# A change to a kernel

A Trainium2 kernel in Tile for eight cores. Each change is traced through the code before it is run; then its result is given, and at the end why.

## The inputs

From the reference program:

~~~python
D_MODEL = 2048
BATCH = 1
SEQ = 256
DEPTH = 2
D_A = D_MODEL // 2
A_HEAD = 128
A_HEADS = D_A // A_HEAD
A_CHUNK = 128
D_B = D_MODEL // 2
B_GROUPS = 4
B_GROUP = D_B // B_GROUPS
B_WINDOWS = (2, 4, 8, 16)
D_C = D_MODEL
C_HEAD = 128
C_HEADS = D_C // C_HEAD
C_CHUNK = 64
D_FF = 5632
CONV_W = 3
N_EVEN = (DEPTH + 1) // 2
N_ODD = DEPTH // 2
ALPHA = (2 * DEPTH) ** 0.25
BETA = (8 * DEPTH) ** -0.25
LN_EPS = 1e-5
kernel_name = 'hybrid_gmlp_pool_hgrn2_convffn_deepnorm'
_first_inputs = setup_float32
_narrow_inputs = setup_float32
~~~

The reference program's inputs, by name, type and shape, before any split over the cores:

~~~text
x: bfloat16 [1, 256, 2048]
ev_w_in: bfloat16 [1, 2048, 3072]
ev_ln_v_g: bfloat16 [1, 1024]
ev_ln_v_b: bfloat16 [1, 1024]
ev_w_s: bfloat16 [1, 8, 128, 128]
ev_b_s: bfloat16 [1, 8, 128]
ev_w_pool: bfloat16 [1, 4, 256, 256]
ev_pool_scale: bfloat16 [1, 1024]
ev_w_out: bfloat16 [1, 2048, 2048]
od_w_in: bfloat16 [1, 2048, 8192]
od_norm_g: bfloat16 [1, 2048]
od_w_out: bfloat16 [1, 2048, 2048]
lb_param: bfloat16 [2, 2048]
ffn_w_up: bfloat16 [2, 2048, 11264]
ffn_conv_w: bfloat16 [2, 3, 11264]
ffn_conv_b: bfloat16 [2, 11264]
ffn_w_down: bfloat16 [2, 5632, 2048]
ln1_g: bfloat16 [2, 2048]
ln1_b: bfloat16 [2, 2048]
ln2_g: bfloat16 [2, 2048]
ln2_b: bfloat16 [2, 2048]
~~~

## The kernel

This version passes the check below.

~~~python
import numpy as np
import ml_dtypes
import concourse.bass as bass
import concourse.tile as tile
import concourse.bass_isa as bass_isa
from concourse import mybir
from concourse.masks import make_identity
BF = mybir.dt.bfloat16
F32 = mybir.dt.float32
I32 = mybir.dt.int32
ALU = mybir.AluOpType
AF = mybir.ActivationFunctionType
AX = mybir.AxisListType
ET = mybir.EngineType
ALL = ("core_a", "core_b", "hbm")
T = 256
D = 2048
FF = 5632
FC = FF // 8
KT = D // 128
EPS = 1e-5
ALPHA = 4 ** 0.25
MAGIC = float(0x5F3759DF)
def input_shard_spec():
    return {
        "ev_w_out": (None, ALL, None),
        "od_norm_g": (None, ALL),
        "od_w_out": (None, ALL, None),
        "lb_param": (None, ALL),
        "ffn_w_down": (None, ALL, None),
    }
def _pool_tables():
    band = np.zeros((4, 128, 3, 128), np.float32)
    rcnt = np.zeros((8, T), np.float32)
    t = np.arange(T)
    for g in range(4):
        win = 2 ** (g + 1)
        cnt = np.minimum(t + 1, win).astype(np.float32)
        rcnt[4 + g] = 1.0 / cnt
        full = ((t[:, None] <= t[None, :]) & (t[:, None] > t[None, :] - win)).astype(np.float32)
        full -= np.diag(cnt)
        band[g, :, 0] = full[:128, :128]
        band[g, :, 1] = full[:128, 128:]
        band[g, :, 2] = full[128:, 128:]
    return band.astype(ml_dtypes.bfloat16), rcnt
def kernel(tc, ins, outs):
    nc = tc.nc
    out = outs[0][0]
    band_np, rcnt_np = _pool_tables()
    band_d = nc.inline_tensor(band_np, name="pool_band")
    mask_d = nc.inline_tensor(np.array([[1.0, 0.0]] * 4 + [[0.0, 1.0]] * 4, np.float32), name="role_mask")
    rone_d = nc.inline_tensor(np.array([[1.0] * 128] * 4 + [[0.0] * 128] * 4, ml_dtypes.bfloat16), name="role_row")
    rcnt_d = nc.inline_tensor(rcnt_np, name="pool_rcnt")
    sync = mybir.DependencyInfo(mybir.DependencyClass.Sync, mybir.DependencyReason.DATA)
    from contextlib import ExitStack
    es = ExitStack()
    with es:
        cst = es.enter_context(tc.sbuf_pool(name="cst", bufs=1))
        wgt = es.enter_context(tc.sbuf_pool(name="wgt", bufs=1))
        act = es.enter_context(tc.sbuf_pool(name="act", bufs=1))
        tmp = es.enter_context(tc.sbuf_pool(name="tmp", bufs=2))
        ps = es.enter_context(tc.psum_pool(name="ps", bufs=3))
        es.enter_context(tc.manual_schedule(engines={ET.PE, ET.SP, ET.Activation, ET.DVE, ET.Pool}))
        HT = range(2)
        xg = [act.tile([128, 8, 256], BF, name=f"xg{h}") for h in HT]
        recv = [act.tile([128, 8, 256], BF, name=f"recv{h}") for h in HT]
        send = [act.tile([128, 8, KT, 16], BF, name=f"send{h}") for h in HT]
        stg = act.tile([128, 8, 4], F32, name="stg")
        xres = [act.tile([128, KT, 16], F32, name=f"xres{h}") for h in HT]
        cc = es.enter_context(tc.collective(
            replica_groups=[list(range(8))],
            shared_outs=[xg[0][:], xg[1][:], recv[0][:], recv[1][:], stg[:]],
            sems=20))
        sem_iter = iter(cc.sems)
        chain = []
        small = []
        queue = []
        last = {}
        def pump(n, after=None):
            for _ in range(n):
                if queue:
                    queue.pop(0)(after)
                    after = None
        def wdma(out_ap, in_ap, depth=2):
            queue.append(lambda after: wdma_now(out_ap, in_ap, depth, after))
        def wdma_now(out_ap, in_ap, depth=2, after=None):
            d = nc.sync.dma_start(out=out_ap, in_=in_ap)
            if after is not None:
                tc.add_manual_dep(d.ins, after.ins.name, sync, reason="an exchange first")
            if depth and len(chain) >= depth:
                tc.add_manual_dep(d.ins, chain[-depth].ins.name, sync, reason="few loads in flight")
            chain.append(d)
            for _ in range(1):
                if small:
                    small.pop(0)()
            return d
        ev = es.enter_context(ExitStack())
        evp = ev.enter_context(tc.sbuf_pool(name="evp", bufs=1))
        zb = cst.tile([128, 512], BF, name="zb")
        nc.vector.memset(zb[:], 0.0)
        def keep_warm(n):
            p = ps.tile([128, 512], F32, tag="out", bufs=2, name="p_warm")
            for _ in range(n):
                nc.tensor.matmul(p[:], zb[:, 0:128], zb[:], start=True, stop=True)
        keep_warm(8)
        warm = cst.tile([128, 1], F32, name="warm")
        nc.vector.memset(warm[:], 0.0)
        nc.scalar.activation(warm[:], warm[:], AF.Gelu_apprx_tanh)
        xs = []
        for h in HT:
            t = evp.tile([128, D], BF, name=f"xs{h}")
            nc.sync.dma_start(out=t[:], in_=ins["x"][0][128 * h:128 * h + 128, :])
            xs.append(t)
        pid = nc.sync.partition_id()
        p4 = pid % 4
        w2 = evp.tile([128, KT, 256], BF, name="w2")
        w1 = evp.tile([128, KT, 256], BF, name="w1")
        def ev_in(t, base, kq, n=8):
            return nc.sync.dma_start(
                out=t[:, n * kq:n * kq + n, :],
                in_=ins["ev_w_in"][0][128 * n * kq:128 * n * (kq + 1), bass.ds(base, 256)]
                .rearrange("(k p) c -> p k c", p=128))
        for kh in range(2):
            ev_in(w2, pid * 256 + 1024, kh)
        rows1 = evp.tile([128, 128], BF, name="rows1")
        for i, nme in enumerate(("ln1_g", "ln1_b", "ln2_g", "ln2_b")):
            nc.scalar.dma_start(out=rows1[32 * i:32 * i + 32, :], in_=ins[nme].rearrange("l (t c) -> (l t) c", c=128))
        wsr = evp.tile([128, 2, 128], BF, name="wsr")
        nc.sync.dma_start(out=wsr[:], in_=ins["ev_w_s"][0][bass.ds(p4 * 2, 2)].rearrange("h t s -> t h s"))
        band = evp.tile([128, 3, 128], BF, name="band")
        nc.sync.dma_start(out=band[:], in_=band_d[bass.ds(p4, 1)].rearrange("o p a c -> p (o a) c"))
        role = evp.tile([128, 2], F32, name="role")
        nc.sync.dma_start(out=role[:], in_=mask_d[bass.ds(pid, 1), :].broadcast_to([128, 2]))
        pscol = evp.tile([128, 2], BF, name="pscol")
        nc.sync.dma_start(out=pscol[:], in_=ins["ev_pool_scale"][0, bass.ds(p4 * 256, 256)]
                          .rearrange("(t c) -> c t", c=128))
        vgb = evp.tile([128, 2, 256], BF, name="vgb")
        nc.sync.dma_start(out=vgb[:, 0, :], in_=ins["ev_ln_v_g"][:, bass.ds(p4 * 256, 256)].broadcast_to([128, 256]))
        nc.sync.dma_start(out=vgb[:, 1, :], in_=ins["ev_ln_v_b"][:, bass.ds(p4 * 256, 256)].broadcast_to([128, 256]))
        rcnt = evp.tile([128, T], F32, name="rcnt")
        nc.sync.dma_start(out=rcnt[:], in_=rcnt_d[bass.ds(pid, 1), :].broadcast_to([128, T]))
        ev_in(w1, p4 * 256, 0)
        ev_in(w1, p4 * 256, 2, 4)
        wpool = evp.tile([128, 2, 256], BF, name="wpool")
        nc.sync.dma_start(out=wpool[:], in_=ins["ev_w_pool"][0][bass.ds(p4, 1)]
                          .rearrange("o (k p) d -> p (o k) d", p=128))
        bsr = evp.tile([128, 256], BF, name="bsr")
        rone = evp.tile([128, 128], BF, name="rone")
        nc.gpsimd.memset(bsr[:], 0.0)
        nc.gpsimd.memset(rone[:], 0.0)
        nc.sync.dma_start(out=bsr[0:1, :], in_=ins["ev_b_s"][0][bass.ds(p4 * 2, 2), :].rearrange("(o h) t -> o (h t)", o=1))
        nc.sync.dma_start(out=rone[0:1, :], in_=rone_d[bass.ds(pid, 1), :])
        rows2 = evp.tile([128, 128], BF, name="rows2")
        nc.vector.memset(rows2[:], 0.0)
        cw, cb = ins["ffn_conv_w"], ins["ffn_conv_b"]
        CWROW, CBROW = {}, {}
        at = 0
        for i, base in ((0, 0), (1, FF)):
            for t0, nt, c0 in ((0, 2, 0), (2, 3, 320)):
                CWROW[i, t0] = (at, nt)
                small.append(lambda at=at, nt=nt, c0=c0, base=base: nc.sync.dma_start(
                    out=rows2[at:at + 6 * nt, :],
                    in_=cw[:, :, bass.ds(pid * FC + base + c0, nt * 128)].rearrange("l j (t c) -> (l j) t c", c=128)))
                at += 6 * nt
        for i, base in ((0, 0), (1, FF)):
            for t0, nt, c0 in ((0, 2, 0), (2, 3, 320)):
                CBROW[i, t0] = (at, nt)
                small.append(lambda at=at, nt=nt, c0=c0, base=base: nc.sync.dma_start(
                    out=rows2[at:at + 2 * nt, :],
                    in_=cb[:, bass.ds(pid * FC + base + c0, nt * 128)].rearrange("l (t c) -> l t c", c=128)))
                at += 2 * nt
        assert at == 80
        for i, base in ((0, 0), (1, FF)):
            small.append(lambda i=i, base=base: nc.sync.dma_start(
                out=rows2[80:86, 64 * i:64 * i + 64],
                in_=cw[:, :, bass.ds(pid * FC + base + 256, 64)].rearrange("l j c -> (l j) c")))
            small.append(lambda i=i, base=base: nc.sync.dma_start(
                out=rows2[86:88, 64 * i:64 * i + 64], in_=cb[:, bass.ds(pid * FC + base + 256, 64)]))
        small.append(lambda: nc.sync.dma_start(
            out=rows2[88:92, :], in_=ins["lb_param"].rearrange("l (t c) -> (l t) c", c=128)))
        ngb = cst.tile([128, 256], BF, name="ngb")
        small.append(lambda: nc.sync.dma_start(out=ngb[:], in_=ins["od_norm_g"][:, :].broadcast_to([128, 256])))
        ta = wgt.tile([128, KT, 768], BF, name="ta")
        tb = wgt.tile([128, KT, 640], BF, name="tb")
        wdn = wgt.tile([128, 6, D], BF, name="wdn")
        def load_up(l):
            w = ins["ffn_w_up"][l]
            nk = 4 if l == 0 else 8
            n = KT // nk
            for t, o, cn, base, c0 in ((ta, 0, 320, 0, 0), (tb, 0, 256, FF, 0),
                                       (ta, 320, 448, FF, 256), (tb, 256, 384, 0, 320)):
                for kh in range(nk):
                    wdma(t[:, n * kh:n * kh + n, o:o + cn],
                         w[128 * n * kh:128 * n * (kh + 1), bass.ds(pid * FC + base + c0, cn)]
                         .rearrange("(k p) c -> p k c", p=128), depth=3 - l)
        def load_down(l):
            w = ins["ffn_w_down"][l]
            nq = 2 + 2 * l
            for q in range(nq):
                c = slice(D // nq * q, D // nq * (q + 1))
                wdma(wdn[:, 0:2, c], w[0:256, c].rearrange("(k p) c -> p k c", p=128), depth=3 - l)
                wdma(wdn[64:128, 5, c], w[256:320, c], depth=3 - l)
                wdma(wdn[:, 2:5, c], w[320:704, c].rearrange("(k p) c -> p k c", p=128), depth=3 - l)
        ident = cst.tile([128, 128], BF, name="ident")
        make_identity(nc, ident[:])
        upper = cst.tile([128, 128], BF, name="upper")
        nc.gpsimd.memset(upper[:], 1.0)
        nc.gpsimd.affine_select(out=upper[:], in_=upper[:], pattern=[[1, 128]], compare_op=ALU.is_ge,
                                fill=0.0, base=0, channel_multiplier=-1)
        bmask = cst.tile([128, 128], BF, name="bmask")
        nc.vector.tensor_copy(out=bmask[:], in_=upper[:])
        nc.vector.memset(bmask[0:64, 64:128], 0.0)
        zeros = cst.tile([128, 64], F32, name="zeros")
        nc.vector.memset(zeros[:], 0.0)
        actT = [act.tile([128, 6, 128], BF, name=f"actT{h}") for h in HT]
        for h in HT:
            nc.gpsimd.memset(actT[h][0:64, 5, :], 0.0)
        hs = act.tile([128, 11, 2 + T], F32, name="hs")
        nc.vector.memset(hs[:, :, 0:2], 0.0)
        wpar = cst.tile([128, 1], F32, name="wpar")
        nc.gpsimd.memset(wpar[:], 0.0)
        nc.gpsimd.partition_all_reduce(wpar[:], wpar[:], 128, bass_isa.ReduceOp.add)
        nc.gpsimd.memset(wdn[0:64, 5, :], 0.0)
        def newton16(x, tag):
            n = x.shape[-1]
            yi = tmp.tile([128, n], I32, name="nw_i" + tag)
            nc.vector.tensor_scalar(out=yi[:], in0=x.bitcast(I32), scalar1=-0.5, scalar2=MAGIC,
                                    op0=ALU.mult, op1=ALU.add)
            yield
            y = yi[:].bitcast(F32)
            for c in (-3.0, -12.0):
                t = tmp.tile([128, n], F32, name="nw_t" + tag)
                nc.vector.tensor_tensor(out=t[:], in0=y, in1=y, op=ALU.mult)
                yield
                nc.vector.tensor_tensor(out=t[:], in0=t[:], in1=x, op=ALU.mult)
                yield
                z = tmp.tile([128, n], F32, name="nw_z" + tag)
                nc.vector.scalar_tensor_tensor(out=z[:], in0=t[:], scalar=c, in1=y, op0=ALU.add, op1=ALU.mult)
                yield
                y = z[:]
            return z
        def drain(g):
            while True:
                try:
                    next(g)
                except StopIteration as e:
                    return e.value
        def drive(main, side, n):
            while True:
                try:
                    next(main)
                except StopIteration as e:
                    return e.value
                for _ in range(n):
                    next(side, None)
        def bc_t(col):
            return col.rearrange("p (c o) -> p c o", o=1).broadcast_to([128, KT, 16])
        def bc_c(row):
            return row.rearrange("p (o t) -> p o t", o=1).broadcast_to([128, KT, 16])
        def reduce_scatter(h):
            sem = next(sem_iter)
            n = cc.remote_dma_broadcast_einops(
                recv[h][:], send[h][:].rearrange("p s c t -> p s (c t)"), remote_sem=sem,
                rearrange="R p S f -> S p R f")
            cc.wait_inc(sem, n, acquire=[recv[h][:]])
        def layer_norm(h, gcol, bcol, pe, rows=False):
            r = recv[h]
            s = tmp.tile([128, KT, 16], F32, name="ln_s", bufs=2)
            sf = s[:].rearrange("p c t -> p (c t)")
            if pe:
                part = ps.tile([128, 256], F32, tag="m", name="p_ln")
                for k in range(8):
                    nc.tensor.matmul(part[:], ident[:], r[:, k, :], start=(k == 0), stop=(k == 7))
                part = part[:]
            else:
                t1 = tmp.tile([128, 4, 256], BF, name="ln_t1", bufs=1)
                nc.vector.tensor_tensor(out=t1[:], in0=r[:, 0:4, :], in1=r[:, 4:8, :], op=ALU.add)
                yield
                t2 = tmp.tile([128, 2, 256], F32, name="ln_t2", bufs=1)
                nc.vector.tensor_tensor(out=t2[:], in0=t1[:, 0:2, :], in1=t1[:, 2:4, :], op=ALU.add)
                yield
                nc.vector.tensor_tensor(out=sf, in0=t2[:, 0, :], in1=t2[:, 1, :], op=ALU.add)
                yield
                part = sf
            nc.vector.scalar_tensor_tensor(out=sf, in0=xres[h][:].rearrange("p c t -> p (c t)"), scalar=ALPHA,
                                           in1=part, op0=ALU.mult, op1=ALU.add)
            yield
            st = tmp.tile([128, 32], F32, name="ln_st")
            ar = tmp.tile([128, 32], F32, name="ln_ar")
            sq = tmp.tile([128, KT, 16], F32, name="ln_sq", bufs=2)
            if pe:
                nc.scalar.activation(sq[:], s[:], AF.Square)
            nc.vector.tensor_reduce(out=st[:, 0:16], in_=s[:].rearrange("p c t -> p t c"), axis=AX.X, op=ALU.add)
            nc.gpsimd.partition_all_reduce(ar[:, 0:16], st[:, 0:16], 128, bass_isa.ReduceOp.add)
            yield
            if not pe:
                nc.vector.tensor_tensor(out=sq[:], in0=s[:], in1=s[:], op=ALU.mult)
                yield
            nc.vector.tensor_reduce(out=st[:, 16:32], in_=sq[:].rearrange("p c t -> p t c"), axis=AX.X, op=ALU.add)
            nc.gpsimd.partition_all_reduce(ar[:, 16:32], st[:, 16:32], 128, bass_isa.ReduceOp.add)
            yield
            m2 = tmp.tile([128, 16], F32, name="ln_m2")
            nc.vector.scalar_tensor_tensor(out=m2[:], in0=ar[:, 0:16], scalar=-1.0 / (D * D), in1=ar[:, 0:16],
                                           op0=ALU.mult, op1=ALU.mult)
            mean = tmp.tile([128, 16], F32, name="ln_mv")
            nc.vector.tensor_scalar(out=mean[:], in0=ar[:, 0:16], scalar1=1.0 / D, scalar2=None, op0=ALU.mult)
            yield
            nc.vector.tensor_scalar(out=m2[:], in0=m2[:], scalar1=EPS, scalar2=None, op0=ALU.add)
            d = tmp.tile([128, KT, 16], F32, name="ln_d", bufs=2)
            nc.vector.tensor_tensor(out=d[:], in0=s[:], in1=bc_c(mean[:]), op=ALU.subtract)
            yield
            var = tmp.tile([128, 16], F32, name="ln_var")
            nc.vector.scalar_tensor_tensor(out=var[:], in0=ar[:, 16:32], scalar=1.0 / D, in1=m2[:],
                                           op0=ALU.mult, op1=ALU.add)
            yield
            nw = newton16(var[:], "l")
            next(nw)
            yield
            next(nw)
            nc.vector.scalar_tensor_tensor(out=d[:], in0=d[:], scalar=1.0 / 16, in1=bc_t(gcol),
                                           op0=ALU.mult, op1=ALU.mult)
            yield
            rs = yield from nw
            nc.vector.tensor_tensor(out=d[:], in0=d[:], in1=bc_c(rs[:]), op=ALU.mult)
            yield
            if rows:
                xb = tmp.tile([128, 2, 16, 8], BF, name="ln_xr")
                for q in range(2):
                    bq = bcol[:, q:16:2].rearrange("p (c o) -> p c o", o=1).broadcast_to([128, 8, 16])
                    nc.vector.tensor_tensor(out=xb[:, q].rearrange("p t c -> p c t"), in0=d[:, q:16:2, :], in1=bq, op=ALU.add)
                yield
                return xb, d
            xb = tmp.tile([128, KT, 16], BF, name="ln_xb")
            last["ln", h] = nc.vector.tensor_tensor(out=xb[:], in0=d[:], in1=bc_t(bcol), op=ALU.add)
            yield
            return xb, d
        def all_gather(h, xb):
            sem = next(sem_iter)
            n = cc.remote_dma_broadcast_einops(
                xg[h][:], xb, remote_sem=sem, repeat="R p f -> S p R f")
            cc.wait_inc(sem, n, acquire=[xg[h][:]])
        def proj_out(h, lhs, rhs, nk, evac="av", late=None):
            tiles = {}
            def mm(q, ks, first, last_):
                if first:
                    tiles[q] = ps.tile([128, 4, 128], F32, tag="out", bufs=2, name="p_out")
                for c in range(4):
                    for k in ks:
                        nc.tensor.matmul(tiles[q][:, c, :], lhs(k, 4 * q + c), rhs(k),
                                         start=(first and c == 0 and k == ks[0]),
                                         stop=(last_ and c == 3 and k == ks[-1]))
            every = list(range(nk))
            if late is not None:
                for q in range(2):
                    mm(q, [k for k in every if k != late], True, False)
                    yield
            for q in range(4):
                if late is not None and q < 2:
                    mm(q, [late], False, True)
                else:
                    mm(q, every, True, True)
                p = tiles[q]
                dst = send[h][:, :, 4 * q:4 * q + 4, :].rearrange("p s c t -> p c s t")
                src = p[:].rearrange("p c (s t) -> p c s t", s=8)
                if evac[q % len(evac)] == "a":
                    last["out", h] = nc.scalar.copy(out=dst, in_=src)
                else:
                    last["out", h] = nc.vector.tensor_copy(out=dst, in_=src)
                yield
            reduce_scatter(h)
        def post(which, l, h, alone=False):
            xb, d = yield from layer_norm(h, ln_col(which, 0, l), ln_col(which, 1, l), alone)
            all_gather(h, xb[:].rearrange("p c t -> p (c t)"))
            nc.vector.tensor_tensor(out=xres[h][:], in0=d[:], in1=bc_t(ln_col(which, 1, l)), op=ALU.add)
        xT = [evp.tile([128, KT, 128], BF, name=f"xT{h}") for h in HT]
        for h in HT:
            for q in range(2):
                p = ps.tile([128, 8, 128], BF, tag="up", name="p_t")
                for c in range(8):
                    ct = 8 * q + c
                    nc.tensor.transpose(p[:, c, :], xs[h][:, 128 * ct:128 * ct + 128], ident[:])
                if q:
                    nc.scalar.copy(out=xT[h][:, 8 * q:8 * q + 8, :], in_=p[:])
                else:
                    nc.vector.tensor_copy(out=xT[h][:, 8 * q:8 * q + 8, :], in_=p[:])
        vst = evp.tile([128, 2, 2], F32, name="vst")
        vg, xbs = [], []
        pv = [ps.tile([128, 256], F32, tag="m", name=f"p_v{h}") for h in HT]
        for kh in range(2):
            for h in HT:
                for k in range(8 * kh, 8 * kh + 8):
                    nc.tensor.matmul(pv[h][:], xT[h][:, k, :], w2[:, k, :], start=(k == 0), stop=(k == KT - 1))
        g16 = evp.tile([128, 256], F32, name="g16")
        for h in HT:
            g = evp.tile([128, 256], F32, name=f"vg{h}")
            nc.scalar.activation(g[:], pv[h][:], AF.Gelu_apprx_tanh, accum_out=vst[:, h, 0:1])
            q = evp.tile([128, 256], F32, name="vsq")
            stat = nc.scalar.activation(q[:], g[:], AF.Square, accum_out=vst[:, h, 1:2])
            vg.append(g)
            t = evp.tile([128, 256], BF, name=f"xbs{h}")
            nc.vector.tensor_copy(out=t[:], in_=pv[h][:])
            xbs.append(t)
            if h == 0:
                nc.vector.tensor_scalar(out=g16[:], in0=vgb[:, 0, :], scalar1=role[:, 0:1], scalar2=1.0 / 16,
                                        op0=ALU.mult, op1=ALU.mult)
            nc.vector.tensor_tensor(out=g[:], in0=g[:], in1=g16[:], op=ALU.mult)
        w = ev_in(w1, p4 * 256, 3, 4)
        tc.add_manual_dep(w.ins, stat.ins.name, sync, reason="the small exchange first")
        wout = evp.tile([128, 2, D], BF, name="wout")
        for q in range(2):
            w = wdma_now(wout[:, :, 1024 * q:1024 * q + 1024],
                     ins["ev_w_out"][0][:, 1024 * q:1024 * q + 1024].rearrange("(k p) c -> p k c", p=128))
        xown = evp.tile([32, D], BF, name="xown")
        for h in HT:
            nc.sync.dma_start(out=xown[16 * h:16 * h + 16, :],
                              in_=ins["x"][0][bass.ds(pid * 16 + 128 * h, 16), :])
        sem = next(sem_iter)
        n = cc.remote_dma_broadcast_einops(stg[:], vst[:].rearrange("p h s -> p (h s)"), remote_sem=sem,
                                           repeat="R p f -> S p R f")
        cc.wait_inc(sem, n, acquire=[stg[:]])
        wsT = evp.tile([128, 2, 128], BF, name="wsT")
        p = ps.tile([128, 2, 128], BF, tag="out", bufs=2, name="p_ws")
        for j in range(2):
            nc.tensor.transpose(p[:, j, :], wsr[:, j, :], ident[:])
        nc.vector.tensor_tensor(out=wsT[:], in0=p[:],
                                in1=upper[:].rearrange("p (o t) -> p o t", o=1).broadcast_to([128, 2, 128]),
                                op=ALU.mult)
        pT = []
        for h in HT:
            p = ps.tile([128, 2, 128], F32, tag="up", name="p_pool")
            for j in range(2):
                cs = slice(128 * j, 128 * j + 128)
                if h == 0:
                    nc.tensor.matmul(p[:, j, :], xbs[0][:, cs], band[:, 0, :], start=True, stop=True)
                else:
                    nc.tensor.matmul(p[:, j, :], xbs[0][:, cs], band[:, 1, :], start=True, stop=False)
                    nc.tensor.matmul(p[:, j, :], xbs[1][:, cs], band[:, 2, :], start=False, stop=True)
            t = evp.tile([128, 2, 128], BF, name=f"pT{h}")
            nc.vector.tensor_tensor(out=t[:], in0=p[:],
                                    in1=rcnt[:, 128 * h:128 * h + 128].rearrange("p (o t) -> p o t", o=1)
                                    .broadcast_to([128, 2, 128]), op=ALU.mult)
            pT.append(t)
        psc = evp.tile([128, 2], F32, name="psc")
        nc.vector.tensor_scalar(out=psc[:], in0=pscol[:], scalar1=role[:, 1:2], scalar2=None, op0=ALU.mult)
        vb1 = evp.tile([128, 256], BF, name="vb1")
        nc.vector.tensor_scalar(out=vb1[:], in0=vgb[:, 1, :], scalar1=role[:, 0:1], scalar2=None, op0=ALU.mult)
        pu = [ps.tile([128, 2, 128], F32, tag="m", name=f"p_u{h}") for h in HT]
        def u_part(kh, h, j):
            for k in range(8 * kh, 8 * kh + 8):
                nc.tensor.matmul(pu[h][:, j, :], w1[:, k, 128 * j:128 * j + 128], xT[h][:, k, :],
                                 start=(k == 0 and j == 0), stop=(k == KT - 1 and j == 1))
        ug = [evp.tile([128, 2, 128], F32, name=f"ug{h}") for h in HT]
        def u_gelu(h):
            g = ug[h]
            nc.scalar.activation(g[:], pu[h][:], AF.Gelu_apprx_tanh)
            for j in range(2):
                nc.scalar.activation(g[:, j, :], g[:, j, :], AF.Identity, bias=psc[:, j:j + 1], scale=role[:, 0:1])
        for h in HT:
            for j in range(2):
                u_part(0, h, j)
        u_part(1, 0, 0)
        u_part(1, 0, 1)
        u_gelu(0)
        pg = [ps.tile([128, 2, 128], F32, tag="up", name=f"p_gate{h}") for h in HT]
        for h in HT:
            for i in range(2):
                for j in range(2):
                    nc.tensor.matmul(pg[h][:, i, :], wpool[:, j, 128 * i:128 * i + 128], pT[h][:, j, :],
                                     start=(i == 0 and j == 0), stop=False)
                nc.tensor.matmul(pg[h][:, i, :], rone[:], bsr[:, 128 * i:128 * i + 128], start=False, stop=False)
        vs = evp.tile([128, 2, 2], F32, name="vs")
        nc.vector.tensor_reduce(out=vs[:].rearrange("p h s -> p (h s)"),
                                in_=stg[:, 0:4, :].rearrange("p r f -> p f r"), axis=AX.X, op=ALU.add)
        nvm = evp.tile([128, 2], F32, name="nvm")
        nc.vector.tensor_scalar(out=nvm[:], in0=vs[:, :, 0], scalar1=-1.0 / 1024, scalar2=None, op0=ALU.mult)
        vvar = evp.tile([128, 2], F32, name="vvar")
        nc.vector.tensor_tensor(out=vvar[:], in0=nvm[:], in1=nvm[:], op=ALU.mult)
        vq = evp.tile([128, 2], F32, name="vq")
        nc.vector.tensor_scalar(out=vq[:], in0=vs[:, :, 1], scalar1=1.0 / 1024, scalar2=EPS, op0=ALU.mult, op1=ALU.add)
        nc.vector.tensor_tensor(out=vvar[:], in0=vq[:], in1=vvar[:], op=ALU.subtract)
        ng = newton16(vvar[:], "v")
        for _ in range(3):
            next(ng)
        for h in HT:
            nc.vector.scalar_tensor_tensor(out=vg[h][:], in0=g16[:], scalar=nvm[:, h:h + 1], in1=vg[h][:],
                                           op0=ALU.mult, op1=ALU.add)
            next(ng)
        vr = drain(ng)
        ys = []
        def gate(h):
            vb = evp.tile([128, 256], BF, name=f"vnb{h}")
            nc.vector.scalar_tensor_tensor(out=vb[:], in0=vg[h][:], scalar=vr[:, h:h + 1], in1=vb1[:],
                                           op0=ALU.mult, op1=ALU.add)
            for j in range(2):
                nc.tensor.matmul(pg[h][:, j, :], vb[:, 128 * j:128 * j + 128], wsT[:, j, :], start=False, stop=(j == 1))
            y = evp.tile([128, 2, 128], BF, name=f"y0{h}")
            nc.vector.tensor_tensor(out=y[:], in0=pg[h][:], in1=ug[h][:], op=ALU.mult)
            ys.append(y)
        def mix_out(h):
            drain(proj_out(h, lambda k, c: wout[:, k, 128 * c:128 * c + 128], lambda k: ys[h][:, k, :], 2, "av"))
        gate(0)
        u_part(1, 1, 0)
        u_part(1, 1, 1)
        u_gelu(1)
        gate(1)
        mix_out(0)
        mix_out(1)
        lcols = cst.tile([128, 128], F32, name="lcols")
        p = ps.tile([128, 128], BF, tag="up", name="p_col")
        nc.tensor.transpose(p[:], rows1[:], ident[:])
        nc.scalar.copy(out=lcols[:], in_=p[:])
        p = ps.tile([128, KT, 32], BF, tag="m", name="p_own")
        for ct in range(KT):
            nc.tensor.transpose(p[:, ct, :], xown[:, 128 * ct:128 * ct + 128], ident[0:32, 0:32])
        for h in HT:
            nc.scalar.copy(out=xres[h][:], in_=p[:, :, 16 * h:16 * h + 16])
        load_up(0)
        load_down(0)
        pump(4)
        pump(1, last["out", 0])
        pump(1, last["out", 1])
        pump(3)
        def conv_col(l, j, i, t):
            if i == 2:
                at = 80 + l * 3 + j if j < 3 else 86 + l
            else:
                at, nt = (CWROW if j < 3 else CBROW)[i, 0 if t < 2 else 2]
                at += (l * 3 + j if j < 3 else l) * nt + (t if t < 2 else t - 2)
            return c2[:, at:at + 1]
        def ln_col(which, b, l):
            at = ((which - 1) * 2 + b) * 32 + l * 16
            return lcols[:, at:at + 16]
        c2 = cst.tile([128, 128], F32, name="c2")
        def param_cols():
            p = ps.tile([128, 128], BF, tag="up", name="p_col")
            nc.tensor.transpose(p[:], rows2[:], ident[:])
            nc.scalar.copy(out=c2[:], in_=p[:])
        def merge(a, b, na, nb):
            live = [a, b]
            while live:
                for g, n in ((a, na), (b, nb)):
                    for _ in range(n):
                        if g in live:
                            try:
                                next(g)
                            except StopIteration:
                                live.remove(g)
        def steps(gen, n):
            for _ in range(n):
                next(gen, None)
        pa, pb = post(1, 0, 0, True), post(1, 0, 1, True)
        drain(pa)
        while small:
            small.pop(0)()
        pump(3, last["ln", 0])
        drain(pb)
        pump(1, last["ln", 1])
        pump(100)
        param_cols()
        ev.close()
        odt = es.enter_context(tc.sbuf_pool(name="odt", bufs=1, reuse_waits="tile"))
        odp = es.enter_context(tc.sbuf_pool(name="odp", bufs=1, reuse_waits="tile"))
        def xrhs(h, k):
            return xg[h][:, :, 16 * k:16 * k + 16]
        def up_lhs(i, t):
            if i == 2:
                return lambda k: ta[:, k, 256:384]
            if (i == 0) == (t < 2):
                o = 128 * t if i == 0 else 384 + 128 * (t - 2)
                return lambda k: ta[:, k, o:o + 128]
            o = 128 * t if i == 1 else 256 + 128 * (t - 2)
            return lambda k: tb[:, k, o:o + 128]
        def up_conv(l, h, i, t, p, j):
            slot = 10 if i == 2 else 2 * t + i
            o = 2 + 128 * h
            a = tmp.tile([128, 128], F32, name=f"cv{i}", bufs=2)
            nc.scalar.activation(a[:], p[:, j, :], AF.Identity, bias=conv_col(l, 3, i, t), scale=conv_col(l, 2, i, t))
            for k, sh in ((1, 1), (0, 2)):
                nc.vector.scalar_tensor_tensor(out=a[:], in0=hs[:, slot, o - sh:o - sh + 128],
                                               scalar=conv_col(l, k, i, t), in1=a[:], op0=ALU.mult, op1=ALU.add)
            return a
        def ffn_up(l, h, pairs):
            tail = None
            for t in pairs:
                kinds = (0, 1) if t < 2 else (1, 0) if t < 5 else (2,)
                split = t == pairs[-1] and t < 5
                p = ps.tile([128, 2, 128], F32, tag="up", name="p_up")
                o, n = 2 + 128 * h, len(kinds)
                s0 = 2 * t if t < 5 else 10
                av = {}
                for j, i in enumerate(kinds):
                    if split and j:
                        p = ps.tile([128, 2, 128], F32, tag="up", name="p_up")
                    w = up_lhs(i, t)
                    at = i % 2
                    for k in range(KT):
                        nc.tensor.matmul(p[:, at, :], w(k), xrhs(h, k), start=(k == 0), stop=(k == KT - 1))
                    if split:
                        nc.scalar.copy(out=hs[:, s0 + at, o:o + 128], in_=p[:, at, :])
                        av[at] = up_conv(l, h, i, t, p, at)
                        yield
                if not split:
                    nc.scalar.copy(out=hs[:, s0:s0 + n, o:o + 128], in_=p[:, 0:n, :])
                    for i in kinds:
                        av[i % 2] = up_conv(l, h, i, t, p, i % 2)
                        yield
                if tail:
                    tail()
                def tail(t=t, av=av):
                    sa = tmp.tile([128, 128], F32, name="sa")
                    if t < 5:
                        nc.scalar.activation(sa[:], av[0][:], AF.Silu)
                        nc.vector.tensor_tensor(out=actT[h][:, t, :], in0=sa[:], in1=av[1][:], op=ALU.mult)
                    else:
                        nc.scalar.activation(sa[64:128, :], av[0][0:64, :], AF.Silu)
                        nc.vector.tensor_tensor(out=actT[h][64:128, 5, :], in0=sa[64:128, :], in1=av[0][64:128, :],
                                                op=ALU.mult)
                yield
            tail()
        def ffn_down(l, h):
            return proj_out(h, lambda k, c: wdn[:, k, 128 * c:128 * c + 128], lambda k: actT[h][:, k, :], 6,
                            "aaav" if l else "a" if h else "av", late=4)
        UP = (0, 1, 5, 2, 3, 4)
        def ffn(l):
            drain(ffn_up(l, 0, (0, 1)))
            drain(ffn_up(l, 1, (0, 1)))
            drain(ffn_up(l, 0, (5, 2, 3, 4)))
            drain(ffn_up(l, 1, (5,)))
            drain(ffn_down(l, 0))
            side_a = post(2, l, 0)
            drain(ffn_up(l, 1, (2, 3, 4)))
            drain(side_a)
            drain(ffn_down(l, 1))
        wod = [odp.tile([128, KT, 256], BF, name=f"wod{i}") for i in range(2)]
        wig = odp.tile([128, KT, 2, 256], BF, name="wig")
        for i in (1, 0, 2, 3):
            for kh in range(4):
                dst = (wod[i][:, 4 * kh:4 * kh + 4, :] if i < 2 else wig[:, 4 * kh:4 * kh + 4, i - 2, :])
                wdma(dst, ins["od_w_in"][0][512 * kh:512 * kh + 512, bass.ds(pid * 256 + 2048 * i, 256)]
                     .rearrange("(k p) c -> p k c", p=128), depth=3)
        wodo = odp.tile([128, 2, D], BF, name="wodo")
        for k in range(2):
            for q in range(2):
                wdma(wodo[:, k, 1024 * q:1024 * q + 1024],
                     ins["od_w_out"][0][128 * k:128 * k + 128, 1024 * q:1024 * q + 1024], depth=3)
        pump(100)
        ffn(0)
        load_up(1)
        load_down(1)
        pump(100)
        lbt = cst.tile([128, 2], F32, name="lbt")
        nc.vector.tensor_tensor(out=lbt[:], in0=c2[:, 88:90], in1=c2[:, 90:92], op=ALU.subtract)
        nc.scalar.activation(lbt[:], lbt[:], AF.Tanh, scale=0.5)
        lc1 = cst.tile([128, 2], F32, name="lc1")
        nc.vector.tensor_scalar(out=lc1[:], in0=lbt[:], scalar1=0.25, scalar2=0.25, op0=ALU.mult, op1=ALU.add)
        lc0 = cst.tile([128, 2], F32, name="lc0")
        nc.vector.tensor_scalar(out=lc0[:], in0=lc1[:], scalar1=-1.0, scalar2=1.0, op0=ALU.mult, op1=ALU.add)
        lcm = cst.tile([128, 2], F32, name="lcm")
        nc.vector.tensor_scalar(out=lcm[:], in0=lc1[:], scalar1=-1.0, scalar2=None, op0=ALU.mult)
        ngh = cst.tile([128, 256], F32, name="ngh")
        nc.vector.tensor_scalar(out=ngh[:], in0=ngb[:], scalar1=1.0 / 32, scalar2=None, op0=ALU.mult)
        half = cst.tile([128, 2], F32, name="half")
        nc.vector.memset(half[:], 0.0)
        nc.vector.memset(half[0:64, 0:1], 1.0)
        nc.vector.memset(half[64:128, 1:2], 1.0)
        Sw = [None]
        qpad = [odp.tile([128, 2, 192], BF, name=f"qpad{h}") for h in HT]
        for h in HT:
            nc.gpsimd.memset(qpad[h][:, :, 64:128], 0.0)
        Sb = [[None, None], [None, None]]
        od = [{}, {}]
        def od_proj(h):
            p = ps.tile([128, 4, 128], F32, tag="m", name="p_qf")
            od[h]["p"] = p
            xc = odp.tile([128, KT, 128], BF, name="xc")
            nc.vector.tensor_copy(out=xc[:].rearrange("p c (r t) -> p c r t", r=8),
                                  in_=xg[h][:].rearrange("p r (c t) -> p c r t", t=16))
            for i in range(2):
                for hd in range(2):
                    for k in range(KT):
                        nc.tensor.matmul(p[:, 2 * (1 - i) + hd, :], wod[1 - i][:, k, 128 * hd:128 * hd + 128],
                                         xrhs(h, k), start=(k == 0), stop=(k == KT - 1))
                    yield
            pig = ps.tile([128, 2, 256], F32, tag="m", name="p_ig")
            od[h]["pig"] = pig
            for k in range(KT):
                nc.tensor.matmul(pig[:], xc[:, k, :], wig[:, k, :, :], start=(k == 0), stop=(k == KT - 1))
                if k % 4 == 3:
                    yield
        def od_elem(h):
            p = od[h]["p"]
            th = odt.tile([128, 2, 128], F32, name="od_th")
            qs = odt.tile([128, 2, 128], F32, name="od_qs")
            f = odt.tile([128, 2, 128], F32, name="od_f")
            kk = odt.tile([128, 2, 128], F32, name="od_k")
            F = odt.tile([128, 2, 2, 64], F32, name=f"od_F{h}")
            rF = odt.tile([128, 2, 2, 64], F32, name="od_rF")
            kd = odt.tile([128, 2, 128], BF, name=f"od_kd{h}")
            od[h].update(F=F, kd=kd)
            nc.scalar.activation(th[:], p[:, 2:4, :], AF.Tanh, scale=0.5)
            for hd in range(2):
                nc.scalar.activation(f[:, hd, :], th[:, hd, :], AF.Identity, bias=lc0[:, hd:hd + 1],
                                     scale=lc1[:, hd:hd + 1])
            nc.scalar.activation(qs[:], p[:, 0:2, :], AF.Silu)
            for hd in range(2):
                for n in range(2):
                    nc.vector.tensor_tensor_scan(out=F[:, hd, n, :], data0=f[:, hd, 64 * n:64 * n + 64],
                                                 data1=zeros[:], initial=1.0, op0=ALU.mult, op1=ALU.add)
                yield
            nc.vector.tensor_scalar(out=kk[:], in0=f[:], scalar1=-1.0, scalar2=1.0, op0=ALU.mult, op1=ALU.add)
            yield
            for hd in range(2):
                nc.vector.reciprocal(rF[:, hd], F[:, hd])
                yield
                nc.vector.tensor_tensor(out=kd[:, hd, :], in0=kk[:, hd, :],
                                        in1=rF[:, hd].rearrange("p n c -> p (n c)"), op=ALU.mult)
                yield
            qp = qpad[h][:].rearrange("p d (n c) -> p d n c", c=64)[:, :, 0:3:2, :]
            nc.vector.tensor_tensor(out=qp, in0=qs[:].rearrange("p d (n c) -> p d n c", c=64), in1=F[:], op=ALU.mult)
            yield
        def od_gate(h):
            pig = od[h]["pig"]
            vb = odt.tile([128, 2, 128], BF, name=f"od_vb{h}")
            vc = odt.tile([128, 2, 2, 128], BF, name=f"od_vc{h}")
            gg = odt.tile([128, 256], F32, name=f"od_gg{h}")
            od[h].update(vb=vb, vc=vc, gg=gg)
            pv = pig[:, 0, :].rearrange("p (d e) -> p d e", d=2)
            for n in range(2):
                nc.scalar.activation(vc[:, :, n, :], pv, AF.Copy, scale=half[:, n:n + 1])
            nc.scalar.copy(out=vb[:], in_=pv)
            gt = odt.tile([128, 256], F32, name="od_gt")
            nc.scalar.activation(gt[:], pig[:, 1, :], AF.Tanh, scale=0.5)
            nc.vector.scalar_tensor_tensor(out=gg[:], in0=gt[:], scalar=1.0, in1=ngh[:], op0=ALU.add, op1=ALU.mult)
        def od_attn(h):
            kd, F = od[h]["kd"], od[h]["F"]
            pt = ps.tile([128, 2, 128], BF, tag="up", name="p_kT")
            for hd in range(2):
                nc.tensor.transpose(pt[:, hd, :], kd[:, hd, :], ident[:])
            p = ps.tile([128, 2, 128], F32, tag="up", name="p_att")
            for hd in range(2):
                rhs = qpad[h][:, hd, :].rearrange("p (n c) -> p n c", c=64)[:, 0:3:2, :]
                nc.tensor.matmul(p[:, hd, :], kd[:, hd, :], rhs, start=True, stop=True)
            kT = odt.tile([128, 2, 128], BF, name="od_kT")
            nc.scalar.copy(out=kT[:], in_=pt[:])
            at = odt.tile([128, 2, 128], BF, name="od_at")
            nc.vector.tensor_tensor(out=at[:], in0=p[:],
                                    in1=bmask[:].rearrange("p (o t) -> p o t", o=1).broadcast_to([128, 2, 128]),
                                    op=ALU.mult)
            yield
            vb, vc = od[h]["vb"], od[h]["vc"]
            pu = ps.tile([128, 2, 2, 128], F32, tag="up", name="p_upd")
            for hd in range(2):
                nc.tensor.matmul(pu[:, hd, :, :], kT[:, hd, :], vc[:, hd, :, :], start=True, stop=True)
            sw = odt.tile([128, 2, 128], F32, name=f"od_sw{h}")
            sb = odt.tile([128, 2, 128], BF, name=f"od_sb{h}1")
            Sb[h][1] = sb
            for hd in range(2):
                if h == 0:
                    nc.scalar.activation(sb[:, hd, :], pu[:, hd, 0, :], AF.Copy, scale=F[:, hd, 0, 63:64])
                    u0 = odt.tile([128, 128], F32, name="od_u0")
                    nc.scalar.copy(out=u0[:], in_=pu[:, hd, 1, :])
                    nc.vector.scalar_tensor_tensor(out=sw[:, hd, :], in0=pu[:, hd, 0, :], scalar=F[:, hd, 0, 63:64],
                                                   in1=u0[:], op0=ALU.mult, op1=ALU.add)
                else:
                    F0 = od[0]["F"]
                    nc.vector.scalar_tensor_tensor(out=sw[:, hd, :], in0=Sw[0][:, hd, :], scalar=F0[:, hd, 1, 63:64],
                                                   in1=pu[:, hd, 0, :], op0=ALU.mult, op1=ALU.add)
                    nc.scalar.activation(sb[:, hd, :], sw[:, hd, :], AF.Copy, scale=F[:, hd, 0, 63:64])
            if h == 0:
                Sw[0] = sw
                sb = odt.tile([128, 2, 128], BF, name="od_sb10")
                Sb[1][0] = sb
                for hd in range(2):
                    nc.scalar.activation(sb[:, hd, :], sw[:, hd, :], AF.Copy, scale=F[:, hd, 1, 63:64])
            yield
            p = ps.tile([128, 2, 128], F32, tag="up", name="p_o")
            for hd in range(2):
                terms = [(at[:, hd, :], vb[:, hd, :])]
                for n in range(2):
                    if Sb[h][n] is not None:
                        terms.append((qpad[h][:, hd, 64 * n:64 * n + 128], Sb[h][n][:, hd, :]))
                for i, (a, b) in enumerate(terms):
                    nc.tensor.matmul(p[:, hd, :], a, b, start=(i == 0), stop=(i == len(terms) - 1))
            ss = odt.tile([128, 2], F32, name="od_ss")
            junk = odt.tile([128, 2, 128], F32, name="od_junk")
            for hd in range(2):
                nc.scalar.activation(junk[:, hd, :], p[:, hd, :], AF.Square, accum_out=ss[:, hd:hd + 1])
            yield
            yu = odt.tile([128, 2, 128], F32, name="od_yu")
            nc.vector.tensor_tensor(out=yu[:].rearrange("p d e -> p (d e)"), in0=p[:].rearrange("p d e -> p (d e)"),
                                    in1=od[h]["gg"][:], op=ALU.mult)
            nc.vector.tensor_scalar(out=ss[:], in0=ss[:], scalar1=1.0 / 128, scalar2=EPS, op0=ALU.mult, op1=ALU.add)
            yield
            r = yield from newton16(ss[:], "o")
            y = odt.tile([128, 2, 128], BF, name="od_y")
            nc.vector.tensor_scalar(out=y[:, 0, :], in0=yu[:, 0, :], scalar1=r[:, 0:1], scalar2=None, op0=ALU.mult)
            nc.scalar.activation(y[:, 1, :], yu[:, 1, :], AF.Copy, scale=r[:, 1:2])
            od[h]["y"] = y
            yield
        def od_turn(h):
            y = od[h]["y"]
            pt = ps.tile([128, 2, 128], BF, tag="up", name="p_yT")
            for hd in range(2):
                nc.tensor.transpose(pt[:, hd, :], y[:, hd, :], ident[:])
            yT = odt.tile([128, 2, 128], BF, name="od_yT")
            nc.scalar.copy(out=yT[:], in_=pt[:])
            od[h]["yT"] = yT
        def od_out(h):
            yT = od[h]["yT"]
            return proj_out(h, lambda k, c: wodo[:, k, 128 * c:128 * c + 128], lambda k: yT[:, k, :], 2)
        pr, ln, el, at = od_proj(0), post(2, 0, 1, True), od_elem(0), od_attn(0)
        steps(pr, 4)
        steps(el, 4)
        steps(ln, 1)
        steps(pr, 4)
        drain(el)
        steps(ln, 4)
        od_gate(0)
        steps(at, 1)
        steps(ln, 3)
        steps(at, 1)
        steps(ln, 2)
        steps(at, 2)
        merge(ln, at, 1, 1)
        od_turn(0)
        drain(od_out(0))
        pr, ln, el, at = od_proj(1), post(1, 1, 0, True), od_elem(1), od_attn(1)
        steps(pr, 4)
        steps(el, 3)
        steps(ln, 1)
        steps(pr, 4)
        merge(ln, el, 3, 1)
        od_gate(1)
        steps(at, 3)
        def rest_b():
            yield from at
            od_turn(1)
            yield
            yield from od_out(1)
        def post_final(h, pe):
            xb, _ = yield from layer_norm(h, ln_col(2, 0, 1), ln_col(2, 1, 1), pe, True)
            p = ps.tile([128, 2, 128], BF, tag="up", name="p_fin")
            for q in range(2):
                nc.tensor.transpose(p[:, q, :], xb[:, q].rearrange("p t c -> p (t c)"), ident[:])
            rows = odt.tile([128, 256], BF, name=f"rows{h}")
            nc.vector.tensor_copy(out=rows[:], in_=p[:].rearrange("p q d -> p (q d)"))
            yield
            all_gather(h, rows[:])
            nc.sync.dma_start(
                out=out[128 * h:128 * h + 128, :].rearrange("(R t) (c j) -> (t c) R j", t=16, j=256),
                in_=xg[h][:])
        side = rest_b()
        drive(ffn_up(1, 0, UP), side, 2)
        drain(side)
        side = post(1, 1, 1)
        drive(ffn_down(1, 0), side, 5)
        drain(side)
        side = post_final(0, False)
        up = ffn_up(1, 1, UP)
        drive(up, side, 1)
        drive(ffn_down(1, 1), side, 3)
        drain(side)
        drain(post_final(1, True))
~~~

## The check

Each version is built for the chip and then run in the instruction-level simulator with its race detector on. The run must end, and the outputs must be finite and agree with the reference within bounds. A version can fail by a data race, a semaphore race, a deadlock, NaN or inf, wrong values, a read of memory that it has not written, or a refusal by the build. The simulator fills memory that was never written with NaN and refuses most reads of bytes that still belong to an earlier tile. Tile gives a tile its slot at its first write; tiles of one tag take their slots in the order in which the code first writes them, while other ready work may be reordered; a deadlock over slots is found when the kernel is built.

## Change 1, to the kernel above

~~~diff
--- before.py
+++ after.py
@@ -598,14 +598,18 @@
                     if split:
                         nc.scalar.copy(out=hs[:, s0 + at, o:o + 128], in_=p[:, at, :])
                         av[at] = up_conv(l, h, i, t, p, at)
+                        if tail:
+                            tail()
+                            tail = None
                         yield
                 if not split:
                     nc.scalar.copy(out=hs[:, s0:s0 + n, o:o + 128], in_=p[:, 0:n, :])
                     for i in kinds:
                         av[i % 2] = up_conv(l, h, i, t, p, i % 2)
+                        if tail:
+                            tail()
+                            tail = None
                         yield
-                if tail:
-                    tail()
                 def tail(t=t, av=av):
                     sa = tmp.tile([128, 128], F32, name="sa")
                     if t < 5:
@@ -619,7 +623,7 @@
             tail()
         def ffn_down(l, h):
             return proj_out(h, lambda k, c: wdn[:, k, 128 * c:128 * c + 128], lambda k: actT[h][:, k, :], 6,
-                            "aaav" if l else "a" if h else "av", late=4)
+                            "a" if h else "av", late=4)
         UP = (0, 1, 5, 2, 3, 4)
         def ffn(l):
             drain(ffn_up(l, 0, (0, 1)))
@@ -627,10 +631,12 @@
             drain(ffn_up(l, 0, (5, 2, 3, 4)))
             drain(ffn_up(l, 1, (5,)))
             drain(ffn_down(l, 0))
-            side_a = post(2, l, 0)
-            drain(ffn_up(l, 1, (2, 3, 4)))
+            side_a = post(2, l, 0, True)
+            drain(ffn_up(l, 1, (2, 3)))
+            steps(side_a, 1)
+            drive(ffn_up(l, 1, (4,)), side_a, 3)
+            drive(ffn_down(l, 1), side_a, 3)
             drain(side_a)
-            drain(ffn_down(l, 1))
         wod = [odp.tile([128, KT, 256], BF, name=f"wod{i}") for i in range(2)]
         wig = odp.tile([128, KT, 2, 256], BF, name="wig")
         for i in (1, 0, 2, 3):
@@ -809,21 +815,26 @@
             yT = od[h]["yT"]
             return proj_out(h, lambda k, c: wodo[:, k, 128 * c:128 * c + 128], lambda k: yT[:, k, :], 2)
         pr, ln, el, at = od_proj(0), post(2, 0, 1, True), od_elem(0), od_attn(0)
-        steps(pr, 4)
-        steps(el, 4)
+        steps(pr, 2)
+        steps(el, 3)
+        steps(pr, 2)
+        steps(el, 2)
         steps(ln, 1)
-        steps(pr, 4)
+        steps(pr, 3)
         drain(el)
-        steps(ln, 4)
+        steps(at, 1)
+        drain(pr)
         od_gate(0)
-        steps(at, 1)
-        steps(ln, 3)
+        steps(ln, 1)
         steps(at, 1)
         steps(ln, 2)
-        steps(at, 2)
-        merge(ln, at, 1, 1)
+        steps(at, 1)
+        steps(ln, 2)
+        while od[0].get("y") is None:
+            steps(at, 1)
         od_turn(0)
-        drain(od_out(0))
+        drive(od_out(0), ln, 3)
+        drain(ln)
         pr, ln, el, at = od_proj(1), post(1, 1, 0, True), od_elem(1), od_attn(1)
         steps(pr, 4)
         steps(el, 3)
@@ -834,6 +845,7 @@
         steps(at, 3)
         def rest_b():
             yield from at
+            yield from pause(4)
             od_turn(1)
             yield
             yield from od_out(1)
@@ -849,15 +861,20 @@
             nc.sync.dma_start(
                 out=out[128 * h:128 * h + 128, :].rearrange("(R t) (c j) -> (t c) R j", t=16, j=256),
                 in_=xg[h][:])
-        side = rest_b()
+        def pause(n):
+            for _ in range(n):
+                yield
+        def ffn1_side():
+            yield from rest_b()
+            yield from post(1, 1, 1, True)
+        side = ffn1_side()
         drive(ffn_up(1, 0, UP), side, 2)
-        drain(side)
-        side = post(1, 1, 1)
         drive(ffn_down(1, 0), side, 5)
         drain(side)
-        side = post_final(0, False)
-        up = ffn_up(1, 1, UP)
-        drive(up, side, 1)
+        side = post_final(0, True)
+        drain(ffn_up(1, 1, UP[:2]))
+        drive(ffn_up(1, 1, UP[2:5]), side, 2)
+        drive(ffn_up(1, 1, UP[5:]), side, 2)
         drive(ffn_down(1, 1), side, 3)
         drain(side)
         drain(post_final(1, True))
~~~

### Trace

**Step 1. The hunks in order.**
- Hunk 1, `ffn_up`: the deferred `tail()` runs after the first `up_conv` of the next pair and is then set to None. It touches tags `cv0`, `cv1`, `cv2` and `sa`, and `actT[h]`.
- Hunk 2, `ffn_down`: the evacuation string becomes `"a" if h else "av"`. It touches `send[h]` and tag `out`.
- Hunk 3, `ffn`: `post(2, l, 0, True)` is interleaved with pair 4 and `ffn_down(l, 1)`. It touches tag `m` (p_ln), the `ln_*` tags, `recv[0]` and `xg[0]`.
- Hunk 4, odd layer, half 0: new interleaving of `pr`, `el`, `ln` and `at`. It touches tags `m` and `up`, the `od_*` tiles and `send[0]`.
- Hunk 5, `rest_b`: `yield from pause(4)` before `od_turn(1)`.
- Hunk 6: `pause` and `ffn1_side` are defined, `post(1, 1, 1, True)` is chained behind `rest_b`, and `post_final(0, True)` runs beside a split `ffn_up(1, 1, ...)`.

**Step 2. Hunk 1: is any `tail` lost or called twice?** For pairs (0, 1), t=0 finds `tail` None and ends by defining it. At t=1 (split) the first kind calls it and sets None; the second kind finds None. The new `def tail` follows, and the final `tail()` after the loop serves t=1. For the single pair (4,), only the final call runs. In a middle trip, t=2 after t=5, `av` of t=5 is bound as a default argument, so it survives. With two slots of `cv0`, the previous pair's tile and the new one coexist, and the old tile's last reader now comes earlier than before. `actT[h][:, t, :]` is written for each t exactly once. No fault here.

**Step 3. Hunk 2.** `evac[q % len(evac)]` with "av" gives a, v, a, v; with "a" always ScalarE. Both read PSUM and write SBUF `send[h]`, legal for both engines. `last["out", h]` is only consumed by the early pumps. Closed.

**Step 4. Hunk 3: counts and slots.** With `pe` true, `layer_norm` yields after the residual sum, two reductions, m2/mean, d, var, the first newton step, the d scaling, five remaining newton yields, d*rs and xb: 15 in all. `steps(side_a, 1)` takes one. `ffn_up(l, 1, (4,))` yields 3 times, so 9 more. `ffn_down(0, 1)` with `late=4` yields 2+4=6 times, so up to 18 more, and `all_gather(0, ...)` falls inside them at side step 16. p_ln (tag `m`) is written and read before the first yield, so its slot is free at once. `ffn_down` holds two `out` tiles, and the side uses none of that tag.

Can the gather overwrite `xg[0]` while a peer still reads it? A peer's `ffn_up(0, 0, ...)` feeds `actT[0]`, then `send[0]`, then `reduce_scatter(0)`, and the layer norm waits for all of that through `acquire=[recv[h][:]]`. The data chain orders it.

**Step 5. Hunk 4, first lines: which parts of p_qf exist when `el` starts?** The new order is `steps(pr, 2)`, then `steps(el, 3)`.

`od_proj(0)` allocates `p = ps.tile([128, 4, 128], F32, tag="m", name="p_qf")`. Its loop writes `p[:, 2 * (1 - i) + hd, :]` and yields after each `hd`:
- step 1: i=0, hd=0, index 2;
- step 2: i=0, hd=1, index 3;
- step 3: i=1, hd=0, index 0;
- step 4: i=1, hd=1, index 1.

After `steps(pr, 2)` only indices 2 and 3 are written, bytes 1024 to 2047 of each partition's bank.

The first step of `od_elem(0)` runs to its first `yield`, which stands at the end of the first trip of the scan loop. Before that loop are:
- `nc.scalar.activation(th[:], p[:, 2:4, :], AF.Tanh, scale=0.5)`, which reads 2 and 3, written;
- the two Identity activations into `f`;
- `nc.scalar.activation(qs[:], p[:, 0:2, :], AF.Silu)`, which reads 0 and 1.

The last is the suspicion: do indices 0 and 1 have a writer before it? Their only writers are pr steps 3 and 4, issued by the second `steps(pr, 2)`, after `steps(el, 3)`. In the old order `steps(pr, 4)` came first, so all four were complete. The diff has no hunk in `od_elem`, so the Silu was not moved.

**Step 6. Can anything turn this read back into order?** Dependencies are tracked from the accesses in the order traced. The Silu comes before the matmuls into 0 and 1, so those later matmuls wait for the Silu as a write after a read; nothing makes the Silu wait for them. A read gets no wait for writers traced after it, and `manual_schedule` lists PE and Activation, so this code does not ask for the reverse order.

What is in those bytes? The range 0:2 is 2*128*4 = 1024 bytes at the start of the bank. Tag `m` has three slots, already used by p_v, p_u, p_own and p_ln. The [128, 256] F32 tiles cover exactly the first 1024 bytes, and p_own, 16*32 BF elements, covers the same 1024. Whatever slot p_qf takes, its first half therefore still belongs to an earlier tile. The start flag of the index-2 matmul does not help: per the Trainium skill's PSUM page, `first_mm` clears written-bits over the bank and leaves the data of unwritten bytes. The check refuses such a read.

**Step 7. Rest of hunk 4.** `pr` has 8 yields: 2+2+3, then `drain(pr)`. `pig` is complete before `od_gate(0)`. The first `at` step needs `kd` and `qpad[0]`, both complete after `drain(el)`. The second needs `vb` and `vc`, written by `od_gate(0)` just before. p_qf, p_ig and p_ln fit the three `m` slots. The `while` loop ends, since `od_attn` sets `od[h]["y"]`. `ln` gets 1+1+2+2=6 steps, then up to 12 beside `od_out(0)`, past its 15 yields. No second fault.

**Step 8. Hunks 5 and 6.** `pause` is defined before `rest_b` is first advanced, so the name resolves. `ffn_up(1, 0, UP)` yields 17 times, giving 34 side steps. `rest_b` has 9+4+1+4=18 yields and `post` 15, so the gather into `xg[1]` comes at step 34. Its peers' `od_proj(1)` reads precede through `send[1]` and `recv[1]`. `UP[:2]`, `UP[2:5]` and `UP[5:]` cover all six pairs once. `post_final(0, True)` has 16 yields, matched by 8*2, and p_fin is filled and copied within one step. These places hold.

**Step 9. Weighing.** One fault is found, and it does not depend on timing: Silu reads `p[:, 0:2, :]` of p_qf before either matmul group that fills it, in every core. The forecast is a refusal at that read, since the bytes still hold an earlier `m` tile. Wrong values would be the consequence only if the read were let through.

Verdict before the run: it reads memory that it has not written, or goes out of bounds (chance of passing: 3 in 100).

### Result

The version read memory that it had not written, or went out of bounds.

~~~text
concourse.bass_interp.WorkerFailure: Worker process crashed during simulation: 1 (exit code 1), 3 (exit code 1), 4 (exit code 1), 5 (exit code 1), 6 (exit code 1), 7 (exit code 1), 8 (exit code 1)
Worker 1 raised RuntimeError: Attempt to read data for psum tensor p_qf_1557 (id: 54) accessed memory that's potentially conflicting with
- p_ln_582 (line 271, id: 25)
(The other workers' errors are in this exception's `raised`, and on stderr.)
~~~

## Trying a fix

Steps 5 and 6 found this fault: the message's `p_qf_1557` is the tile whose half `p[:, 0:2, :]` Silu reads before pr steps 3 and 4, and `p_ln_582` (id 25) is the earlier `m` tile. Silu must follow both groups; moving it keeps the new interleaving.

~~~diff
--- before.py
+++ after.py
@@ -708,5 +708,4 @@
                 nc.scalar.activation(f[:, hd, :], th[:, hd, :], AF.Identity, bias=lc0[:, hd:hd + 1],
                                      scale=lc1[:, hd:hd + 1])
-            nc.scalar.activation(qs[:], p[:, 0:2, :], AF.Silu)
             for hd in range(2):
                 for n in range(2):
@@ -716,4 +715,5 @@
             nc.vector.tensor_scalar(out=kk[:], in0=f[:], scalar1=-1.0, scalar2=1.0, op0=ALU.mult, op1=ALU.add)
             yield
+            nc.scalar.activation(qs[:], p[:, 0:2, :], AF.Silu)
             for hd in range(2):
                 nc.vector.reciprocal(rF[:, hd], F[:, hd])
~~~

Silu now opens the fourth step of `od_elem`. For half 0 that comes after `steps(el, 3)` and both `steps(pr, 2)`, for half 1 after `steps(pr, 4)`, so all of `p_qf` is written. Its only reader, the product into `qp`, still follows. The yield count is unchanged. In half 1 `p_qf` lives longer beside `p_ln` and `p_ig`, but three `m` slots hold them. A second fault among the new interleavings is the remaining risk, and looks small. Chance of passing: 90 in 100.

The patched version passed the check.

The run confirms that the patched version passes with all six hunks in place; it was not run on a chip, and no hunk was run alone. The patch cures the fault: the Silu now follows all four matmul groups. It gives up only the Silu's early issue. Putting `steps(pr, 4)` before the first `steps(el, 3)` in half 0 is another place, at the price of the new overlap.

## Why change 1 failed

The deciding rule, that most reads of bytes still owned by an earlier tile are refused, comes from the check's text. The missing writer comes from the code. Before the change, `steps(pr, 4)` ran ahead of `steps(el, 4)` and protected the Silu.

A chip would be harmed too (not run): Silu would read stale data, which reaches `qpad` and the output.

The trace in hindsight. The forecast was right. Step 5 decided it, by matching the first two `pr` yields to indices 2 and 3 and finding the Silu ahead of the first `yield` in `od_elem`. Step 6 foresaw the earlier tag `m` tile. Which `post` call made that tile is not printed; likely one of the `post(1, 0, ...)` calls. The yield counts of Steps 4, 7 and 8 recount as stated: 15 for `post`, 8 for `pr`, 18 for `rest_b`, 17 for `ffn_up(1, 0, UP)`, 16 for `post_final`. The doubts closed in Steps 2, 3, 4 and 8 concern code that the patch leaves unchanged and that passes in the patched version; the simulator pass says nothing of a chip. No second fault showed.

To carry over. When step counts between interleaved generators change, list what the producer has written at each yield, and check it against everything the consumer reads before its own next yield, not only against its first instruction.
